# A change to a kernel

A Trainium2 kernel in Tile for eight cores. Each change is traced through the code before it is run; then its result is given, and at the end why.

## The inputs

From the reference program:

~~~python
D_MODEL = 1024
BATCH = 1
SEQ = 256
DEPTH = 2
D_MIX = D_MODEL
N_MIXERS = 4
D_GROUP = D_MIX // N_MIXERS
HEADS_PER_MIXER = 4
HEAD_DIM = D_GROUP // HEADS_PER_MIXER
POOL_WINDOWS = (2, 4, 8, 16)
CONV_WIDTH = 3
CHUNK = 128
D_FF = 2816
D_IN = D_GROUP * 7
SPLITS = tuple(D_GROUP * i for i in (1, 2, 3, 4, 5, 6))
ALPHA = (2 * DEPTH) ** 0.25
BETA = (8 * DEPTH) ** -0.25
LN_EPS = 1e-5
kernel_name = "hybrid_headgroup_fourier_pool_conv_gmlp_encoder"
_drawn_inputs = setup_float32
def setup_float32(seed: int = 0) -> dict:
    key = jax.random.key(0)
    ks = jax.random.split(key, 24)
    L = DEPTH
    def nrm(k, shape, scale):
        return jax.random.normal(k, shape, jnp.float32) * scale
    return {
        "x": nrm(ks[0], (BATCH, SEQ, D_MODEL), 1.0),
        "ffn1_w_gate": nrm(ks[1], (L, D_MODEL, D_FF), D_MODEL ** -0.5),
        "ffn1_w_up": nrm(ks[2], (L, D_MODEL, D_FF), D_MODEL ** -0.5),
        "ffn1_w_down": nrm(ks[3], (L, D_FF, D_MODEL), BETA * D_FF ** -0.5),
        "ln1_g": 1.0 + nrm(ks[4], (L, D_MODEL), 0.05),
        "ln1_b": nrm(ks[5], (L, D_MODEL), 0.02),
        "mix_w_in": nrm(ks[6], (L, D_MODEL, D_IN), D_MODEL ** -0.5),
        "pool_w": nrm(ks[7], (L, HEADS_PER_MIXER, HEAD_DIM, HEAD_DIM), HEAD_DIM ** -0.5),
        "pool_scale": 1.0 + nrm(ks[8], (L, D_GROUP), 0.1),
        "conv_w": nrm(ks[9], (L, CONV_WIDTH, D_GROUP), CONV_WIDTH ** -0.5),
        "gmlp_ln_g": 1.0 + nrm(ks[10], (L, D_GROUP), 0.05),
        "gmlp_ln_b": nrm(ks[11], (L, D_GROUP), 0.02),
        "gmlp_w_s": nrm(ks[12], (L, HEADS_PER_MIXER, CHUNK, CHUNK), CHUNK ** -0.5),
        "gmlp_b_s": 1.0 + nrm(ks[13], (L, HEADS_PER_MIXER, CHUNK), 0.02),
        "mix_w_out": nrm(ks[14], (L, D_MIX, D_MODEL), BETA * D_MIX ** -0.5),
        "ln2_g": 1.0 + nrm(ks[15], (L, D_MODEL), 0.05),
        "ln2_b": nrm(ks[16], (L, D_MODEL), 0.02),
        "ffn2_w_gate": nrm(ks[17], (L, D_MODEL, D_FF), D_MODEL ** -0.5),
        "ffn2_w_up": nrm(ks[18], (L, D_MODEL, D_FF), D_MODEL ** -0.5),
        "ffn2_w_down": nrm(ks[19], (L, D_FF, D_MODEL), BETA * D_FF ** -0.5),
        "ln3_g": 1.0 + nrm(ks[20], (L, D_MODEL), 0.05),
        "ln3_b": nrm(ks[21], (L, D_MODEL), 0.02),
    }
def setup_float32(seed=0):
    import zlib
    import numpy as np
    out = dict(_drawn_inputs(seed))
    spreads = {}
    factors = {'pool_scale': 10.966, 'gmlp_ln_g': 17.499, 'gmlp_ln_b': 43.366, 'gmlp_b_s': 22.001}
    for name, (base, spread) in spreads.items():
        noise = np.random.default_rng([zlib.crc32(name.encode()), seed]).standard_normal(out[name].shape)
        drawn = base * np.exp(spread * noise) if base else spread * noise
        out[name] = __import__('jax').numpy.asarray(drawn.astype(out[name].dtype))
    for name, factor in factors.items():
        out[name] = (out[name] * factor).astype(out[name].dtype)
    return out
def setup_inputs():
    return {k: jnp.asarray(v).astype(jnp.bfloat16) for k, v in setup_float32(0).items()}
~~~

## The kernel

This version passes the check below. Parts that the changes do not touch are left out, as marked.

~~~python
import numpy as np
import ml_dtypes
from concourse import mybir
import concourse.bass as bass
BF = mybir.dt.bfloat16
F32 = mybir.dt.float32
AF = mybir.ActivationFunctionType
ALU = mybir.AluOpType
ENG = mybir.EngineType
DEPTH = 2
D = 1024
FF = 352
FT = ((0, 128), (128, 128), (256, 96))
ALPHA = (2 * DEPTH) ** 0.25
EPS = 1e-5
GROUP = [list(range(8))]
NB = 6
YSPLIT = {(0, 1): 64, (1, 0): 64, (3, 1): 64, (4, 0): 64, (5, 1): 64}
ZSPLIT = {(1, 0): 64, (4, 0): 64}
def input_shard_spec():
    ax = ("core_a", "core_b", "hbm")
    return {
        "ffn1_w_gate": (None, None, ax),
        "ffn1_w_up": (None, None, ax),
        "ffn1_w_down": (None, ax, None),
        "ffn2_w_gate": (None, None, ax),
        "ffn2_w_up": (None, None, ax),
        "ffn2_w_down": (None, ax, None),
    }
def _tables():
# ... lines 31 to 48 left out
    for r in range(8):
        for j in range(3):
            for l in range(DEPTH):
                for q in range(2):
                    own[r, (2 * j + q) * 16 + l * 8 + r, 4 * j + 2 * l + q] = 1
    return dft_seq, dft_head, np.stack(bands).astype(bf), own.astype(bf)
def kernel(tc, ins, outs):
    nc = tc.nc
    V, A, G, PE, SP = nc.vector, nc.scalar, nc.gpsimd, nc.tensor, nc.sync
# ... lines 58 to 71 left out
    LNS = ("ln1", "ln2", "ln3")
    with tc.sbuf_pool(name="w", bufs=1) as wp, tc.sbuf_pool(name="xb", bufs=1) as xp, \
            tc.sbuf_pool(name="tmp", bufs=2) as tp, tc.psum_pool(name="ps", bufs=1) as pp:
        def T(shape, dt, name):
            return wp.tile(shape, dt, name=name)
        def psum(shape, dt, tag, bufs, name):
            return pp.tile(shape, dt, tag=tag, bufs=bufs, name=name)
        def gu_bank(shape, name, dt=F32):
            return psum(shape, dt, "gu", 3, name)
        def misc_bank(shape, name, dt=F32):
            return psum(shape, dt, "misc", 3, name)
        state = {"anchor": None}
        def load(dst, src):
            ins_ = SP.dma_start(out=dst, in_=src)
            if state["anchor"] is not None:
                tc.add_manual_dep(
                    ins_.ins, state["anchor"].ins.name,
                    mybir.DependencyInfo(mybir.DependencyClass.Sync, mybir.DependencyReason.DATA), reason="pace")
            return ins_
        identb = T([128, 128], BF, "identb")
        xn = T([128, 2, D], BF, "xn")
        A.dma_start(out=identb[:], in_=identb_d[:, :])
        SP.dma_start(out=xn[:, 0, :], in_=x_in[0, 0:128, :])
        SP.dma_start(out=xn[:, 1, :], in_=x_in[0, 128:256, :])
# ... lines 96 to 99 left out
        wd = [T([128, 3, D], BF, f"wd{i}") for i in range(4)]
        def ffn_loads(i):
            l, nm = i // 2, ("ffn1", "ffn2")[i % 2]
            g = ins[nm + "_w_gate"][l].rearrange("(k p) f -> p k f", p=128)
            u = ins[nm + "_w_up"][l].rearrange("(k p) f -> p k f", p=128)
            dn = ins[nm + "_w_down"][l]
            r = []
            for k in range(0, 8, 2):
                r.append(lambda k=k: load(wg[i][:, k:k + 2, :], g[:, k:k + 2, :]))
                r.append(lambda k=k: load(wu[i][:, k:k + 2, :], u[:, k:k + 2, :]))
            r.append(lambda: load(wd[i][:, 0, :], dn[0:128, :]))
            r.append(lambda: load(wd[i][:, 1, :], dn[128:256, :]))
            r.append(lambda: load(wd[i][0:96, 2, :], dn[256:352, :]))
            return r
        wap = [T([128, 8, 128], BF, f"wap{l}") for l in range(DEPTH)]
        wnf = [T([128, 8 * 352 + 32], BF, f"wn{l}") for l in range(DEPTH)]
        wn = [t[:, 0:8 * 352].rearrange("p (k f) -> p k f", k=8) for t in wnf]
# ... lines 117 to 132 left out
        def mix_loads(l):
            wi = ins["mix_w_in"][l].rearrange("(k p) c -> p k c", p=128)
            wo_d = ins["mix_w_out"][l].rearrange("(m r) d -> m r d", m=4)
            r = []
            r.append(lambda: load(wap[l][:, :, 0:64], wi[:, :, bass.ds(grp * 64, 64)]))
            r.append(lambda: load(wap[l][:, :, 64:128], wi[:, :, bass.ds(grp * 64 + 256, 64)]))
            for q in range(4):
                r.append(lambda q=q: load(wt[l][:, :, 32 * q:32 * q + 32], wi[:, :, bass.ds(pid * 32 + 256 * (q + 2), 32)]))
            for k in range(0, 8, 4):
                r.append(lambda k=k: load(wn[l][:, k:k + 4, 96:352], wi[:, k:k + 4, 1536:1792]))
            for p, m in enumerate((2, 0, 1, 3)):
                r.append(lambda p=p, m=m: load(wo[l][32 * p:32 * p + 32, :],
                                               wo_d[m:m + 1, bass.ds(pid * 32, 32), :].rearrange("o r d -> (o r) d")))
            return r
        warm = T([128, 512], BF, "warm")
        V.memset(warm[:], 0.0)
        ones_b = T([128, 1], BF, "ones_b")
        V.memset(ones_b[:], 1.0 / D)
        e_bs = T([128, 128], BF, "e_bs")
        V.memset(e_bs[:], 0.0)
        V.memset(e_bs[0:1, 96:128], 1.0)
        mhalf = T([128, 1], F32, "mhalf")
        V.memset(mhalf[:], -0.5)
        epsln = T([128, 1], F32, "epsln")
        V.memset(epsln[:], EPS / ALPHA ** 2)
        own_bc = T([96, 2, 128], BF, "own_bc")
        lm = [T([128, 128], BF, f"lm{h}") for h in range(2)]
        for h in range(2):
            V.memset(lm[h][:], 0.0)
            V.memset(lm[h][:, 3:4], 1.0)
        qall = [T([128, 416], BF, f"qall{h}") for h in range(2)]
        vn = [T([128, 128], BF, f"vn{h}") for h in range(2)]
        zc = T([128, 258], BF, "zc")
        gbx = T([128, 6, 2, 8], BF, "gbx")
        selx = T([96, 6, 128], BF, "selx")
        corrx = T([128, 6, 128], BF, "corrx")
        cctm = T([128, 4, 2, 128], BF, "cct")
        cct = [cctm[:, t] for t in range(3)]
        for t in (fold[0], bse):
            G.memset(t[:], 0.0)
        small = []
        for i, nm in enumerate(LNS):
            for j, q in enumerate(("g", "b")):
                small.append((lnr[(2 * i + j) * 16:(2 * i + j) * 16 + 16, :], ins[f"{nm}_{q}"].rearrange("l (k p) -> (l k) p", p=128)))
        small.append((ownsel[:], own_sel[bass.ds(gpid, 1), :, :].rearrange("o r c -> (o r) c")))
        small.append((fold[0][0:64, 0:64], dft_head[bass.ds(gpar, 1), :, :].rearrange("o c j -> (o c) j")))
        small.append((pw[64:128, :, :], ins["pool_w"][:, bass.ds(ggrp, 1), :, bass.ds(gpar * 32, 32)].rearrange("l o c j -> (o c) l j")))
        small.append((psc[64:128, :, :], ins["pool_scale"][None, :, bass.ds(gpid * 32, 32)].to_broadcast([64, DEPTH, 32])))
        for dst, src in small:
            G.dma_start(out=dst, in_=src)
        V.memset(selx[:], 0.0)
        for t in wnf:
            V.memset(t[:, 8 * 352:], 0.0)
        for t in (*wgf, *wuf):
            V.memset(t[:, 8 * FF:8 * FF + 32], 0.0)
        for t in (fold[1], *convd, *qall, *vn, zc, cctm):
            G.memset(t[:], 0.0)
        ml0, ml1 = mix_loads(0), mix_loads(1)
        big = ffn_loads(0) + ml0[:2] + ml0[6:8]
        for i, f in enumerate(big):
            f()
        late = []
        late.append((wsr[:], ins["gmlp_w_s"][:, bass.ds(grp, 1), :, :].rearrange("l o q k -> (o q) l k")))
        late.append((cw[32:64, :, :], ins["conv_w"][:, :, bass.ds(pid * 32, 32)].rearrange("l k c -> c l k")))
        late.append((bse[0:1, :, :], ins["gmlp_b_s"][:, bass.ds(grp, 1), :].rearrange("l o q -> o l q")))
        late.append((gmg[:], ins["gmlp_ln_g"][None, :, bass.ds(pid * 32, 32)].to_broadcast([128, DEPTH, 32])))
        late.append((gmb[:], ins["gmlp_ln_b"][None, :, bass.ds(pid * 32, 32)].to_broadcast([128, DEPTH, 32])))
        queue = ml0[2:6] + [lambda d=d: load(*d) for d in late]
        queue += [lambda: load(dseq[:], dft_seq[:, :].rearrange("(t p) c -> p t c", p=128)),
                 lambda: load(band[:], bands[bass.ds(grp, 1), :, :].rearrange("o (t p) c -> p (o t) c", p=128))]
        queue += ml0[8:] + ffn_loads(1)
        f2 = ffn_loads(2)
        f3 = ffn_loads(3)
        queue += f2 + ml1[:8] + f3[:6] + ml1[8:] + f3[6:]
        def pace(anchor, n):
            state["anchor"] = anchor
            for _ in range(n):
                if queue:
                    queue.pop(0)()
        corrg = [T([128, 2, 384], BF, f"corrg{i}") for i in range(2)]
        corrm = T([128, 512], BF, "corrm")
        lnown = T([128, 12], F32, "lnown")
        def bufs(shape, dt, nm):
            return [[xp.tile(shape, dt, name=f"{nm}{b}{h}") for h in range(2)] for b in range(NB)]
        def two(shape, dt, nm):
            t = [[xp.tile(shape, dt, name=f"{nm}{b}{h}") for h in range(2)] for b in range(2)]
            return [t[b % 2] for b in range(NB)]
        def cut(t, n):
            return [(t[:, 8 * c:8 * c + 8 * n].rearrange("p (r f) -> p r f", r=8), c, n) for c in range(0, 128, n)]
        ysend, yrecv = two([128, 8 * 128], BF, "ys"), bufs([128, 8 * 128], BF, "yr")
        zsend = two([128, 128], BF, "zs")
        zbuf = bufs([128, 8 * 128], BF, "zr")
        ypieces = {(b, h): (cut(ysend[b][h], YSPLIT.get((b, h), 128)), cut(yrecv[b][h], YSPLIT.get((b, h), 128)))
                   for b in range(NB) for h in range(2)}
        zpieces = {(b, h): cut(zbuf[b][h], ZSPLIT.get((b, h), 128)) for b in range(NB) for h in range(2)}
        zrecv = [[zbuf[b][h][:].rearrange("p (r f) -> p r f", r=8) for h in range(2)] for b in range(NB)]
        ssend, srecv = two([128, 2], F32, "ss"), bufs([128, 8, 2], F32, "sr")
        ends = [(0, 0, 128), (1, 0, 128)]
        osend = [xp.tile([n, 128], BF, name=f"os{i}") for i, (h, c, n) in enumerate(ends)]
        orecv = [xp.tile([n, 8, 128], BF, name=f"or{i}") for i, (h, c, n) in enumerate(ends)]
        esend = [xp.tile([n, 2], F32, name=f"es{i}") for i, (h, c, n) in enumerate(ends)]
        erecv = [xp.tile([n, 8, 2], F32, name=f"er{i}") for i, (h, c, n) in enumerate(ends)]
        shared = [t[:] for g_ in (yrecv, zbuf[:NB - 1], srecv[:NB - 1], [orecv, erecv]) for r in g_ for t in r]
        xt0 = xp.tile([128, 8, 256], BF, name="xt0")
        xres = [[xp.tile([128, 128], BF, name=f"xres{p}{h}") for h in range(2)] for p in range(2)]
        rows = [[xp.tile([128, 128], BF, name=f"rows{p}{h}") for h in range(2)] for p in range(2)]
        rbc = [[xp.tile([128, 128], BF, name=f"rbc{p}{h}") for h in range(2)] for p in range(2)]
        rs = [xp.tile([128, 1], F32, name=f"rs{h}") for h in range(2)]
        rsb = [xp.tile([128, 1], BF, name=f"rsb{h}") for h in range(2)]
        epsv = [xp.tile([128, 1], F32, name=f"epsv{h}") for h in range(2)]
        with tc.collective(replica_groups=GROUP, shared_outs=shared, sems=45) as cc, \
                tc.manual_schedule(engines={ENG.PE, ENG.DVE, ENG.Activation, ENG.Pool}):
            sem_i = [0]
            def exchange(dst, src, **kw):
                s = cc.sems[sem_i[0]]
                sem_i[0] += 1
                inc = cc.remote_dma_broadcast_einops(dst, src, remote_sem=s, **kw)
                cc.wait_inc(s, inc, acquire=[dst])
            def all_gather(dst, src):
                exchange(dst, src, repeat="R p f -> S p R f")
            def all_to_all(dst, src):
                exchange(dst, src, rearrange="R p S f -> S p R f")
            def warm_up(n):
                w = misc_bank([128, 512], "wps")
                for i in range(n):
                    PE.matmul(w[:], warm[:, 0:128], warm[:], start=True, stop=True)
            def initial():
                for h in range(2):
                    for kk in range(0, 8, 4):
                        t = misc_bank([128, 4, 128], "tps", BF)
                        for k in range(4):
                            PE.transpose(t[:, k, :], xn[:, h, (kk + k) * 128:(kk + k + 1) * 128], identb[:])
                        if kk:
                            A.activation(xt0[:, kk:kk + 4, 128 * h:128 * h + 128], t[:], AF.Copy)
                        else:
                            V.tensor_copy(xt0[:, kk:kk + 4, 128 * h:128 * h + 128], t[:])
            def prep_own():
                for h in range(2):
                    V.tensor_copy(xres[1][h][:].rearrange("p (o t) -> p o t", o=1), xt0[:, bass.ds(vpid, 1), 128 * h:128 * h + 128])
            def prep_lnown():
                o = misc_bank([128, 12], "ops")
                PE.matmul(o[:], lnr[:], ownsel[:], start=True, stop=True)
                V.tensor_copy(lnown[:], o[:])
            def prep_ln():
                t = gu_bank([128, 96], "tps", BF)
                PE.transpose(t[:], lnr[:], identb[0:96, 0:96])
                tv = t[:].rearrange("p (j q l k) -> p j l q k", j=3, q=2, l=DEPTH)
                for l in range(DEPTH):
                    V.tensor_copy(gbx[:, 3 * l:3 * l + 3, :, :], tv[:, :, l])
                V.tensor_copy(selx[:, 0:5, 2:4], ownsel[:, 0:10].rearrange("p (a q) -> p a q", q=2))
                for q in range(2):
                    V.tensor_copy(own_bc[:, q, :], ownsel[:, 10 + q:11 + q].to_broadcast([96, 128]))
            def prep_corrx():
                for a0, n in ((0, 4), (4, 2)):
                    t = misc_bank([128, 4, 128], "cps")
                    for a in range(n):
                        PE.matmul(t[:, a, :], selx[:, a0 + a, :], lnr[:], start=True, stop=True)
                    A.activation(corrx[:, a0:a0 + n, :], t[:, 0:n, :], AF.Copy)
            def prep_mix_small(l):
                if l:
                    G.tensor_copy(fold[l][0:64, 0:64], fold[0][0:64, 0:64])
                G.tensor_tensor(fold[l][64:128, 64:96], pw[64:128, l, :], psc[64:128, l, :], ALU.mult)
            def prep_mix_conv(l):
                cwf = tp.tile([64, 3], F32, name="cwf")
                if l:
                    G.tensor_copy(cwf[32:64, :], cw[32:64, l, :])
                else:
                    A.activation(cwf[32:64, :], cw[32:64, l, :], AF.Copy)
                for k in range(3):
                    if l:
                        G.tensor_scalar(convd[l][32:64, k, 0:32], identb[32:64, 32:64], cwf[32:64, k:k + 1], None, ALU.mult)
                    else:
                        A.activation(convd[l][32:64, k, 0:32], identb[32:64, 32:64], AF.Copy, scale=cwf[32:64, k:k + 1])
            class Fold:
                def __init__(self, l, bank):
                    self.l, self.bank = l, bank
                def t(self, kk):
                    t = self.bank([128, 4, 128], "tps", dt=BF)
                    for k in range(4):
                        PE.transpose(t[:, k, :], wap[self.l][:, kk + k, :], identb[:])
                    self.w = tp.tile([128, 4, 128], BF, name="wapt")
                    A.activation(self.w[:], t[:], AF.Copy)
                def m(self, kk):
                    f = self.bank([128, 4, 96], "fps")
                    for k in range(4):
                        PE.matmul(f[:, k, :], self.w[:, k, :], fold[self.l][:], start=True, stop=True)
                    if self.l == 0 and kk:
                        V.tensor_copy(wn[self.l][:, kk:kk + 4, 0:96], f[:])
                    else:
                        A.activation(wn[self.l][:, kk:kk + 4, 0:96], f[:], AF.Copy)
            def prep_mix_ws(l):
                t = misc_bank([128, 128], "tps", BF)
                PE.transpose(t[:], wsr[:, l, :], identb[:])
                A.activation(wst[l][:], t[:], AF.Copy)
            def y_bank(shape, name):
                return psum(shape, F32, "y", 2, name)
            def down_send(b, h, lhs, rhs, nk, scale, order, banks, mid=None, pre=None):
                src, dst = ypieces[b, h]
                ys = [[banks[2 * i + q]([128, 4, n], "yps") for q in range(2)] for i, (_, c, n) in enumerate(src)]
                first = None
                for k, i in order:
                    if mid is not None and k == nk - 1:
                        mid()
                        mid = None
                    _, c, n = src[i]
                    for q in range(2):
                        for d in range(4):
                            m = PE.matmul(ys[i][q][:, d, :], lhs(k, 4 * q + d), rhs(k)[:, c:c + n], start=(k == 0 and d == 0), stop=(k == nk - 1 and d == 3))
                            first = first or m
                if pre is not None:
                    pre()
                for i, (v, c, n) in enumerate(src):
                    V.tensor_scalar(v[:, 0:4, :], ys[i][0][:], scale, None, ALU.mult)
                    A.activation(v[:, 4:8, :], ys[i][1][:], AF.Copy, scale=scale)
                    all_to_all(dst[i][0], v)
                return first
            class Red:
                def __init__(self, b, h, j, l, corr_prev, end=None):
                    self.b, self.h, self.j, self.l, self.cp, self.end = b, h, j, l, corr_prev, end
                    self.c, self.n = (0, 128) if end is None else ends[end][1:]
                    self.pairs = {}
                def pair(self):
                    for v, c, n in ypieces[self.b, self.h][1]:
                        t = tp.tile([128, 4, n], BF, name=f"pair{n}")
                        V.tensor_tensor(t[:], v[:, 0:4, :], v[:, 4:8, :], ALU.add)
                        self.pairs[c] = t
                def sums(self, send=True, moments=True):
                    b, h, p = self.b, self.h, (self.b + 1) % 2
                    self.z, first = [], None
                    for _, c0, n0 in (zpieces[b, h] if self.end is None else ypieces[b, h][1]):
                        z = misc_bank([128, n0], "zps")
                        m = PE.matmul(z[:], identb[:], xres[p][h][:, c0:c0 + n0], start=True, stop=False)
                        first = first or m
                        if self.cp is not None:
                            PE.matmul(z[:], corrx[:, self.cp, :], rows[p][h][:, c0:c0 + n0], start=False, stop=False)
                        ys = [(v, c, n) for v, c, n in ypieces[b, h][1] if c0 <= c < c0 + n0]
                        for v, c, n in ys:
                            v, m = (self.pairs[c], 4) if c in self.pairs else (v, 8)
                            for r in range(m):
                                PE.matmul(z[:, c - c0:c - c0 + n], identb[:], v[:, r, :], start=False, stop=(r == m - 1 and c + n == c0 + n0))
                        self.z.append((z, c0, n0))
                        if self.end is None:
                            A.activation(zsend[b][h][:, c0:c0 + n0], z[:], AF.Copy, scale=lnown[:, self.col():self.col() + 1])
                    self.zb = tp.tile([128, 2, 128], BF, name="zb")
                    if send:
                        self.send()
                    if moments:
                        self.moments()
                    return first
                def col(self):
                    return 4 * self.j + 2 * self.l
                def moments(self):
                    for z, c, n in self.z:
                        A.activation(self.zb[:, 0, c:c + n], z[:], AF.Copy)
                        A.activation(self.zb[:, 1, c:c + n], z[:], AF.Square)
                        if self.end is not None:
                            A.activation(zsend[self.b][self.h][:, c:c + n], z[:], AF.Copy, scale=lnown[:, self.col():self.col() + 1])
                def send(self):
                    b, h = self.b, self.h
                    if self.end is None:
                        for v, c, n in zpieces[b, h]:
                            all_gather(v, zsend[b][h][:, c:c + n])
                def stats(self):
                    b, h, c, n = self.b, self.h, self.c, self.n
                    snd, rcv = (ssend[b][h], srecv[b][h]) if self.end is None else (esend[self.end], erecv[self.end])
                    s = misc_bank([n, 2], "sps")
                    for i in range(2):
                        PE.matmul(s[:, i:i + 1], self.zb[:, i, c:c + n], ones_b[:], start=True, stop=True)
                    V.tensor_copy(snd[:], s[:])
                    all_gather(rcv[:], snd[:])
            def chain_steps(b, h):
                st = tp.tile([128, 2], F32, name="st")
                V.tensor_reduce(st[:], srecv[b][h][:].rearrange("p r s -> p s r"), mybir.AxisListType.X, ALU.add)
                yield
                msq = tp.tile([128, 1], F32, name="msq")
                V.scalar_tensor_tensor(msq[:], st[:, 0:1], st[:, 0:1], epsln[:], ALU.mult, ALU.subtract)
                yield
                var = tp.tile([128, 1], F32, name="var")
# ... lines 411 to 419 left out
            def run(*gens):
                gens = list(gens)
                while gens:
                    gens = [g for g in gens if next(g, gens) is not gens]
            def chain(b, h):
                run(chain_steps(b, h))
            def chain_bc(b, h, act=False):
                p = b % 2
                t = misc_bank([128, 128], "bps")
                first = PE.matmul(t[:], lm[h][:], identb[:], start=True, stop=True)
                A.activation(rows[p][h][:], t[:], AF.Copy)
                t = misc_bank([128, 128], "bps")
                PE.matmul(t[:], rsb[h][:].to_broadcast([128, 128]), identb[:], start=True, stop=True)
                if act:
                    A.activation(rbc[p][h][:], t[:], AF.Copy)
                else:
                    V.tensor_copy(rbc[p][h][:], t[:])
                return first
            def residual(b, h):
                p = b % 2
                V.tensor_tensor(xres[p][h][:], zsend[b][h][:], rbc[p][h][:], ALU.mult)
            class Ffn:
                def __init__(self, b, i):
                    self.b, self.i, self.g, self.ht, self.e = b, i, {}, {}, {}
                def mm(self, h, t, j, ps=None):
                    f0, fn = FT[t]
                    zs = zpieces[self.b - 1, h]
                    ps = range(len(zs)) if ps is None else ps
                    if (h, t) not in self.g:
                        self.g[h, t] = gu_bank([128, 2, 128], "gps")
                    g, w = self.g[h, t], (wgf, wuf)[j][self.i]
                    first = None
                    for i in ps:
                        z, c, n = zs[i]
                        for k in range(8):
                            m = PE.matmul(g[:, j, c:c + n], w[:, k * FF + f0:k * FF + f0 + 128], z[:, k, :], start=(i == 0 and j == 0 and k == 0), stop=False)
                            first = first or m
                    return first
                def gu(self, h, t, ps=None):
                    m = self.mm(h, t, 0, ps)
                    self.mm(h, t, 1, ps)
                    return m
                def corr_mm(self, t, bank=misc_bank):
                    f0 = FT[t][0]
                    c = bank([128, 2, 2], "gbps")
                    first = None
                    for j, w in enumerate((wgf, wuf)):
                        for k in range(8):
                            m = PE.matmul(c[:, j, :], w[self.i][:, k * FF + f0:k * FF + f0 + 128], gbx[:, self.b - 1, :, k], start=(j == 0 and k == 0), stop=(j == 1 and k == 7))
                            first = first or m
                    V.tensor_copy(cct[t][:, :, 0:2], c[:])
                    return first
                def corr_t(self, t0, n):
                    c = psum([128, 2, 2, 128], F32, "y", 2, "cps")
                    for t in range(n):
                        for j in range(2):
                            PE.matmul(c[:, j, t, :], cct[t0 + t][:, j, :], identb[:], start=(t == 0 and j == 0), stop=(t == n - 1 and j == 1))
                    A.activation(corrg[self.b % 2][:, :, 128 * t0:128 * (t0 + n)].rearrange("p j (t c) -> p j t c", c=128), c[:, :, 0:n, :], AF.Copy)
                def prep_corr(self):
                    for t in range(3):
                        self.corr_mm(t)
                    self.corr_t(0, 2)
                    self.corr_t(2, 1)
                def corr(self, h, t):
                    f0, fn = FT[t]
                    p = (self.b - 1) % 2
                    for j in range(2):
                        PE.matmul(self.g[h, t][:, j, :], corrg[self.b % 2][:, j, 128 * t:128 * t + 128], rows[p][h][:], start=False, stop=(j == 1))
                def ep(self, h, t):
                    f0, fn = FT[t]
                    p = (self.b - 1) % 2
                    if h not in self.ht:
                        self.ht[h] = tp.tile([128, 3, 128], BF, name="ht")
                    g = self.g.pop((h, t))
                    tg = tp.tile([128, 128], BF, name=f"tg{t}")
                    tu = tp.tile([128, 128], BF, name=f"tu{t}")
                    sg = tp.tile([128, 128], BF, name=f"sg{t}")
# ... lines 497 to 500 left out
                def ht_(self, h, t):
                    fn = FT[t][1]
                    tu, sg = self.e.pop(t)
                    V.tensor_tensor(self.ht[h][0:fn, t, :], tu[0:fn, :], sg[0:fn, :], ALU.mult)
                def first_gu(self, h, ks):
                    i = self.i
                    if ks[0] == 0:
                        self.g[h] = [(misc_bank if h else gu_bank)([128, 2, 128], "gps0") for _ in range(3)]
                    for t, (f0, fn) in enumerate(FT):
                        for j in range(2):
                            for k in ks:
                                PE.matmul(self.g[h][t][0:fn, j, :], wg[i][:, k, f0:f0 + fn] if j == 0 else wu[i][:, k, f0:f0 + fn],
                                          xt0[:, k, 128 * h:128 * h + 128], start=(k == 0 and j == 0), stop=(k == 7 and j == 1))
                def first_ep(self, h):
                    ht = tp.tile([128, 3, 128], BF, name="ht")
                    self.ht[h] = ht
                    for t, (f0, fn) in enumerate(FT):
                        sg = tp.tile([128, 128], BF, name=f"sg{t}")
                        g = self.g[h][t]
                        A.activation(sg[0:fn, :], g[0:fn, 0, :], AF.Silu)
                        V.tensor_tensor(ht[0:fn, t, :], g[0:fn, 1, :], sg[0:fn, :], ALU.mult)
                def down(self, h, mid=None, pre=None):
                    ht, i = self.ht[h], self.i
                    if self.b == 0 and h:
                        order, banks = tuple((k, i) for i in range(2) for k in range(3)), (gu_bank, gu_bank, y_bank, y_bank)
                    elif (self.b, h) in YSPLIT:
                        order, banks = ((0, 0), (0, 1), (1, 0), (2, 0), (1, 1), (2, 1)), (y_bank, y_bank, gu_bank, gu_bank)
                    else:
                        order, banks = ((0, 0), (1, 0), (2, 0)), (y_bank, y_bank)
                    return down_send(self.b, h, lambda k, d: wd[i][0:FT[k][1], k, d * 128:(d + 1) * 128],
                                     lambda k: ht[0:FT[k][1], k, :], 3, 0.5 / ALPHA, order, banks, mid, pre)
# ... lines 532 to 567 left out
                def second_half(self, red, n1, n2, mid):
# ... lines 569 to 583 left out
                    self.corr(1, 2)
                    red.sums(moments=False)
                    self.ep(1, 2)
                    red.moments()
                    self.ht_(1, 2)
                    pace(self.down(1, mid=lambda: (mid[1](), red.stats())), n2)
                    residual(p, 1)
                def half(self, h, red, n1, n2, mid=(), pre=None):
                    mid = list(mid)
                    def between():
                        if mid:
                            mid.pop(0)()
                    split = len(zpieces[self.b - 1, h]) > 1
                    if (h, 0) in self.g:
                        pace(self.mm(h, 0, 1), n1)
                    else:
                        pace(self.gu(h, 0, (0,)), n1)
                        chain(self.b - 1, h)
                    if pre is not None:
# ... lines 603 to 623 left out
                    if red is not None:
                        red.sums(moments=False)
                    self.ep(h, 2)
                    if red is not None:
# ... lines 628 to 631 left out
                    if h == 0:
                        self.mm(1, 0, 0)
                        c1 = chain_steps(self.b - 1, 1)
                        for _ in range(4):
                            next(c1)
                    pace(self.down(h, mid=red.stats if red is not None else None), n2)
                    if c1 is not None:
                        run(c1)
                    residual(self.b - 1, h)
            class Mix:
                def __init__(self, b, l):
                    self.b, self.l, self.cc = b, l, None
                    self.n, self.t, self.gbu, self.y, self.yt, self.bst, self.mv, self.fv, self.hs, self.vt = ({} for _ in range(10))
                def projt(self, h, ks=range(8)):
                    l, z = self.l, zrecv[self.b - 1][h]
                    if ks[0]:
                        t = self.t[h]
                    else:
                        t = gu_bank([128, 128], "tpp") if h == 0 else psum([128, 128], F32, "y", 2, "tpp")
                    first = None
                    for k in ks:
                        m = PE.matmul(t[:], wt[l][:, k, :], z[:, k, :], start=(k == 0), stop=False)
                        first = first or m
                    self.t[h] = t
                    return first
                def prep_corr(self, ts=range(4), bank=misc_bank):
                    l = self.l
                    if self.cc is None:
                        self.cc, self.left = bank([128, 4, 2], "gbps"), 32
                    c = self.cc
                    for t in ts:
                        for k in range(8):
                            w = wt[l][:, k, :] if t == 0 else wnf[l][:, k * 352 + 128 * (t - 1):k * 352 + 128 * t]
                            PE.matmul(c[:, t, :], w, gbx[:, self.b - 1, :, k], start=(self.left == 32), stop=(self.left == 1))
                            self.left -= 1
                    return c
                def prep_corr_e(self, c):
                    V.tensor_copy(cctm[:, :, 0, 0:2], c[:])
                def prep_corr_t(self):
                    c = misc_bank([128, 4, 128], "cps")
                    for t in range(4):
                        PE.matmul(c[:, t, :], cctm[:, t, 0, :], identb[:], start=(t == 0), stop=(t == 3))
                    A.activation(corrm[:], c[:], AF.Copy)
                def projn(self, h, ks=range(8)):
                    l, z = self.l, zrecv[self.b - 1][h]
                    n = gu_bank([128, 352], "nps") if ks[0] == 0 else self.n[h]
                    first = None
                    for k in ks:
                        m = PE.matmul(n[:], z[:, k, :], wn[l][:, k, :], start=(k == 0), stop=False)
                        first = first or m
                    self.n[h] = n
                    return first
                def ep_n(self, h):
                    p = (self.b - 1) % 2
                    PE.matmul(self.n[h][:], rows[p][h][:], corrm[:, 128:480], start=False, stop=True)
                def ep_t(self, h):
                    p = (self.b - 1) % 2
                    PE.matmul(self.t[h][:], corrm[:, 0:128], rows[p][h][:], start=False, stop=True)
                def stat(self, h):
                    n = self.n[h]
                    self.bst[h] = tp.tile([128, 6], F32, name="bst")
                    V.bn_stats(self.bst[h][:], n[:, 96:352])
                def fpool(self, h):
                    n = self.n[h]
                    A.activation(qall[h][:, 32:416].rearrange("p (a c) -> p a c", c=128)[:, :, 0:32],
                                 n[:, 0:96].rearrange("p (a c) -> p a c", c=32), AF.Copy, scale=rs[h][:])
                def aggr(self, h):
                    self.mv[h] = tp.tile([128, 2], F32, name="mv")
                    V.bn_aggr(self.mv[h][:], self.bst[h][:])
                def norm(self, h):
                    ve = tp.tile([128, 1], F32, name="ve")
                    V.tensor_tensor(ve[:], self.mv[h][:, 1:2], epsv[h][:], ALU.add)
                    self.fv[h] = tp.tile([128, 1], F32, name="fv")
                    G.tensor_tensor(self.fv[h][:], ve[:], mhalf[:], ALU.pow)
                def gates(self, h):
                    p = (self.b - 1) % 2
                    tt = tp.tile([128, 128], BF, name=f"tt{h}")
                    V.tensor_tensor(tt[:], self.t.pop(h)[:], rbc[p][h][:], ALU.mult)
                    self.hs[h] = tp.tile([64, 128], BF, name="hs")
                    A.activation(self.hs[h][32:64, :], tt[64:96, :], AF.Copy)
                    self.gbu[h] = tt
                def val(self, h):
                    l, n = self.l, self.n.pop(h)
                    self.vt[h] = tp.tile([128, 32], F32, name="vt")
                    V.scalar_tensor_tensor(self.vt[h][:], n[:, bass.ds(vpid * 32 + 96, 32)], self.mv[h][:, 0:1], gmg[:, l, :], ALU.subtract, ALU.mult)
                def conv(self, h):
                    V.tensor_tensor(zc[32:64, 1 + 128 * h:129 + 128 * h], self.gbu[h][32:64, :], self.hs[h][32:64, :], ALU.mult)
                def vnorm(self, h):
                    V.scalar_tensor_tensor(vn[h][:, 96:128], self.vt[h][:], self.fv[h][:], gmb[:, self.l, :], ALU.mult, ALU.add)
                def ones(self, h):
                    for q in (32, 64):
                        A.activation(self.gbu[h][q:q + 32, :], warm[q:q + 32, 0:128], AF.Copy, bias=1.0)
                def fill_bank(self, late=False):
                    self.fb = gu_bank([128, 512], "fps2") if late else psum([128, 512], F32, "y", 2, "fps2")
                def fill(self, n):
                    for i in range(n):
                        PE.matmul(self.fb[:], warm[:, 0:128], warm[:], start=True, stop=True)
                def out_a(self, h, s):
                    l = self.l
                    c = slice(128 * h, 128 * h + 128)
                    if s == 0:
                        self.y[h] = misc_bank([128, 128], "yp")
                        PE.matmul(self.y[h][:], e_bs[:], bse[:, l, :], start=True, stop=False)
                    y = self.y[h]
                    PE.matmul(y[:], qall[s][:, 0:128], dseq[:, s, 128 * h:128 * h + 128], start=False, stop=False)
                    PE.matmul(y[:], qall[s][:, 128:256], dseq[:, s, 256 + 128 * h:384 + 128 * h], start=False, stop=False)
                    PE.matmul(y[:], qall[s][:, 224:352], band[:, s, c], start=False, stop=False)
                def out_b(self, h):
                    l, y = self.l, self.y[h]
                    for k in range(3):
                        PE.matmul(y[:], convd[l][:, k, :], zc[:, k + 128 * h:k + 128 * h + 128], start=False, stop=False)
                    PE.matmul(y[:], vn[h][:], wst[l][:], start=False, stop=True)
                    yt = tp.tile([128, 128], BF, name="yt")
                    V.tensor_tensor(yt[:], y[:], self.gbu[h][:], ALU.mult)
                    self.yt[h] = yt
                def down(self, h):
                    l, yt = self.l, self.yt[h]
                    n = len(ypieces[self.b, h][0])
                    return down_send(self.b, h, lambda k, d: wo[l][:, d * 128:(d + 1) * 128], lambda k: yt[:], 1, 1.0 / ALPHA,
                                     [(0, i) for i in range(n)], (gu_bank, misc_bank) if h else (y_bank, y_bank, gu_bank, gu_bank))
            warm_up(5)
            initial()
            prep_own()
            f0 = Ffn(0, 0)
            f0.first_gu(0, (0, 1))
            f0.first_gu(1, (0, 1))
            f0.first_gu(0, (2, 3))
            f0.first_gu(1, (2, 3))
            f0.first_gu(0, (4, 5))
            f0.first_gu(0, (6, 7))
            f0.first_ep(0)
            f0.first_gu(1, (4, 5))
            f0.first_gu(1, (6, 7))
            f0.first_ep(1)
            prep_mix_small(0)
            f0.down(0)
            pace(f0.down(1), 2)
            prep_lnown()
            fd = Fold(0, misc_bank)
            fd.t(0)
            prep_ln()
            r0, pend = Red(0, 0, 0, 0, None), Red(0, 1, 0, 0, None)
            mx = Mix(1, 0)
            pace(r0.sums(), 7)
            fd.m(0)
            fd.t(4)
            mx.prep_corr((2,), gu_bank)
            r0.stats()
            pend.sums(False)
            pend.send()
            fd.m(4)
            mx.prep_corr((3,))
            mx.prep_corr((1,))
            b = 1
            for l in range(DEPTH):
                if l:
                    mx = Mix(b, l)
                c0, c1 = chain_steps(b - 1, 0), chain_steps(b - 1, 1)
                if l:
                    cc_ = mx.prep_corr()
                    pace(mx.projt(0), 4)
                    next(c0)
                    mx.prep_corr_e(cc_)
                    run(c0)
                    mx.prep_corr_t()
                    pend.sums()
                    mx.projn(0, range(5))
                    pend.stats()
                    chain_bc(b - 1, 0)
                    mx.projn(0, range(5, 8))
                    mx.fill_bank()
                    mx.ep_n(0)
                    mx.ep_t(0)
                    pace(mx.projn(1), 6)
                    for _ in range(3):
                        next(c1)
                    mx.stat(0)
                    mx.fpool(0)
                    next(c1)
                    mx.aggr(0)
                    run(c1)
                    mx.norm(0)
                    mx.projt(1, range(4))
                    chain_bc(b - 1, 1)
                    mx.projt(1, range(4, 8))
                    mx.gates(0)
                    mx.val(0)
                    mx.ep_n(1)
                    mx.ep_t(1)
                    mx.stat(1)
                    mx.fpool(1)
                    mx.gates(1)
                    mx.aggr(1)
                    mx.conv(0)
                    mx.norm(1)
                    mx.vnorm(0)
                    mx.ones(0)
                else:
                    mx.projn(0, range(1))
                    pace(mx.projn(0, range(1, 3)), 9)
                    next(c0)
                    pend.stats()
                    mx.projn(0, range(3, 8))
                    prep_mix_conv(0)
                    next(c0)
                    next(c0)
                    mx.prep_corr_e(mx.prep_corr((0,)))
                    prep_mix_ws(0)
                    mx.prep_corr_t()
# ... lines 841 to 846 left out
                    mx.fill_bank()
                    pace(mx.projt(0), 3)
                    run(c1)
                    chain_bc(b - 1, 0)
                    pace(mx.projn(1, range(3, 5)), 2)
                    mx.ep_n(0)
                    mx.stat(0)
# ... lines 854 to 883 left out
                mx.out_b(1)
                mx.down(0)
                mx.down(1)
                if not l:
                    prep_corrx()
# ... lines 889 to 897 left out
                if not l:
                    f.corr_mm(0, y_bank)
                ra.sums()
                f.corr_mm(1, y_bank)
                rb.sums(False)
                ra.stats()
                rb.send()
                f.corr_mm(2, y_bank)
                if not l:
                    prep_mix_small(1)
                b += 1
                pend = None
                prev = DEPTH + l
                blocks = [(2 * l + 1, 2, l)]
                if l + 1 < DEPTH:
                    blocks.append((2 * l + 2, 0, l + 1))
                for n, (i, j, ll) in enumerate(blocks):
                    last = i == 3
                    extra = [] if n else [lambda: f.corr_t(0, 2), lambda: f.corr_t(2, 1)]
                    if len(blocks) > 1 and n == 1:
                        fd = Fold(l + 1, misc_bank)
                        extra = [lambda: fd.t(0), lambda: fd.m(0), lambda: fd.t(4), lambda: (fd.m(4), prep_mix_ws(l + 1))]
                    if n:
                        f.first_half(2, 6, extra, pend)
                    else:
                        f.half(0, None, 8, 2, extra[:2], rb.stats)
                    red = Red(b, 0, j, ll, prev, 0 if last else None)
                    if n:
                        f.second_half(red, 5, 0, extra[2:])
                    else:
                        f.half(1, red, 4, 0, extra[2:])
                    pend = Red(b, 1, j, ll, prev, 1 if last else None)
                    prev = DEPTH * j + ll
                    b += 1
                    if n + 1 < len(blocks):
                        f = Ffn(b, blocks[n + 1][0])
            gb_bc = xp.tile([128, 2, 128], F32, name="gb_bc")
# ... lines 935 to 938 left out
            def finish(e):
                h, c, n = ends[e]
                zt = gu_bank([n, 128], "ops")
                PE.matmul(zt[:], zsend[NB - 1][h][:, c:c + n], identb[:], start=True, stop=True)
                yield
                st = tp.tile([128, 2], F32, name="st")
                V.tensor_reduce(st[0:n, :], erecv[e][:].rearrange("p r s -> p s r"), mybir.AxisListType.X, ALU.add)
                yield
                msq = tp.tile([128, 1], F32, name="msq")
                V.scalar_tensor_tensor(msq[0:n, :], st[0:n, 0:1], st[0:n, 0:1], epsln[0:n, :], ALU.mult, ALU.subtract)
                yield
                var = tp.tile([128, 1], F32, name="var")
                V.tensor_tensor(var[0:n, :], st[0:n, 1:2], msq[0:n, :], ALU.subtract)
                rstd = tp.tile([128, 1], F32, name="rstd")
                G.tensor_tensor(rstd[0:n, :], var[0:n, :], mhalf[0:n, :], ALU.pow)
                nm = tp.tile([128, 1], F32, name="nm")
                V.tensor_scalar(nm[0:n, :], st[0:n, 0:1], -1.0, None, ALU.mult)
                yield
                w = tp.tile([128, 128], F32, name="wl")
# ... lines 958 to 960 left out
            def gather_out(e, c, n):
                all_gather(orecv[e][c:c + n], osend[e][c:c + n])
# ... lines 963 to 965 left out
            mx.fill(3)
            pend.sums()
            pend.stats()
            run(finish(1))
            for e, c, n in ((0, 0, 128), (1, 0, 64), (1, 64, 64)):
# ... lines 971 to 974 left out
~~~

## The check

Each version is built for the chip and then run in the instruction-level simulator with its race detector on. The run must end, and the outputs must be finite and agree with the reference within bounds. A version can fail by a data race, a semaphore race, a deadlock, NaN or inf, wrong values, a read of memory that it has not written, or a refusal by the build. The simulator fills memory that was never written with NaN and refuses most reads of bytes that still belong to an earlier tile. Tile gives a tile its slot at its first write; tiles of one tag take their slots in the order in which the code first writes them, while other ready work may be reordered; a deadlock over slots is found when the kernel is built. The race detector takes semaphore waits and drains, with what follows from them, as order. Queue order serves between TensorE's matmuls and transposes, except in the row-tile case below; on another engine it does not order a compute instruction's write after an earlier compute instruction's read, whatever the distance. It also counts as data races, when nothing orders them, two engines on one PSUM bank and 32-partition quadrant, reads included; two matmuls from different row tiles of one tiling mode into one bank and quadrant; and two Pool instructions in which different Q7 cores both read or both write the same 16 partitions, the cores being counted from each operand's start partition. A wait on an engine's compute instruction covers its earlier compute instructions. Most reads of SBUF or PSUM bytes last written under another tensor's name are refused, padding included.

## Change 1, to the kernel above

~~~diff
--- before.py
+++ after.py
@@ -188,7 +188,7 @@
         for t in (fold[1], *convd, *qall, *vn, zc, cctm):
             G.memset(t[:], 0.0)
         ml0, ml1 = mix_loads(0), mix_loads(1)
-        big = ffn_loads(0) + ml0[:2] + ml0[6:8]
+        big = ffn_loads(0) + ml0[:2] + ml0[6:8] + ml0[2:3]
         for i, f in enumerate(big):
             f()
         late = []
@@ -197,7 +197,7 @@
         late.append((bse[0:1, :, :], ins["gmlp_b_s"][:, bass.ds(grp, 1), :].rearrange("l o q -> o l q")))
         late.append((gmg[:], ins["gmlp_ln_g"][None, :, bass.ds(pid * 32, 32)].to_broadcast([128, DEPTH, 32])))
         late.append((gmb[:], ins["gmlp_ln_b"][None, :, bass.ds(pid * 32, 32)].to_broadcast([128, DEPTH, 32])))
-        queue = ml0[2:6] + [lambda d=d: load(*d) for d in late]
+        queue = ml0[3:6] + [lambda d=d: load(*d) for d in late]
         queue += [lambda: load(dseq[:], dft_seq[:, :].rearrange("(t p) c -> p t c", p=128)),
                  lambda: load(band[:], bands[bass.ds(grp, 1), :, :].rearrange("o (t p) c -> p (o t) c", p=128))]
         queue += ml0[8:] + ffn_loads(1)
@@ -308,15 +308,18 @@
                     self.l, self.bank = l, bank
                 def t(self, kk):
                     t = self.bank([128, 4, 128], "tps", dt=BF)
+                    first = None
                     for k in range(4):
-                        PE.transpose(t[:, k, :], wap[self.l][:, kk + k, :], identb[:])
+                        m = PE.transpose(t[:, k, :], wap[self.l][:, kk + k, :], identb[:])
+                        first = first or m
                     self.w = tp.tile([128, 4, 128], BF, name="wapt")
                     A.activation(self.w[:], t[:], AF.Copy)
+                    return first
                 def m(self, kk):
                     f = self.bank([128, 4, 96], "fps")
                     for k in range(4):
                         PE.matmul(f[:, k, :], self.w[:, k, :], fold[self.l][:], start=True, stop=True)
-                    if self.l == 0 and kk:
+                    if self.l == 0:
                         V.tensor_copy(wn[self.l][:, kk:kk + 4, 0:96], f[:])
                     else:
                         A.activation(wn[self.l][:, kk:kk + 4, 0:96], f[:], AF.Copy)
@@ -765,23 +768,22 @@
             f0.first_ep(1)
             prep_mix_small(0)
             f0.down(0)
-            pace(f0.down(1), 2)
+            f0.down(1)
             prep_lnown()
             fd = Fold(0, misc_bank)
-            fd.t(0)
+            pace(fd.t(0), 2)
             prep_ln()
             r0, pend = Red(0, 0, 0, 0, None), Red(0, 1, 0, 0, None)
             mx = Mix(1, 0)
-            pace(r0.sums(), 7)
+            r0.sums()
             fd.m(0)
             fd.t(4)
+            pace(pend.sums(False), 6)
+            r0.stats()
+            pend.send()
             mx.prep_corr((2,), gu_bank)
-            r0.stats()
-            pend.sums(False)
-            pend.send()
             fd.m(4)
-            mx.prep_corr((3,))
-            mx.prep_corr((1,))
+            mx.prep_corr((3, 1))
             b = 1
             for l in range(DEPTH):
                 if l:
~~~

### Trace

1. The hunks in order, without judgement.
 - `big` gains `ml0[2:3]`: the load of `wt[0][:, :, 0:32]` is issued directly on SP, with no anchor.
 - `queue` starts at `ml0[3:6]` instead of `ml0[2:6]`.
 - `Fold.t` returns its first transpose.
 - `Fold.m` uses `V.tensor_copy` for both `kk` of layer 0. The write to `wn[0][:, 0:4, 0:96]` moves from ACT to DVE.
 - In the main sequence, pacing moves from `f0.down(1)` (2) and `r0.sums()` (7) to `fd.t(0)` (2) and `pend.sums(False)` (6).
 - `pend.sums(False)` now stands before `r0.stats()`, touching misc banks, tag `zb` and `zsend[0][1]`.
 - `mx.prep_corr((2,), gu_bank)` moves behind `pend.send()`, and `(3,)` and `(1,)` merge into `(3, 1)`.

2. Loads: is one lost or doubled? The list `ml0` has 2 `wap` loads (0, 1), 4 `wt` loads (2 to 5), 2 `wn` loads (6, 7) and 4 `wo` loads (8 to 11). After the change `big` takes 0, 1, 6, 7 and 2, and `queue` takes 3 to 5 and then `ml0[8:]`. Each appears once. The early load writes a fresh tile from an input, with the same `pid` slice as before, and `state["anchor"]` is None at that moment, so `load` skips the manual dependency. No earlier printed reader of `wt[0]` exists.

3. Does any consumer now precede its load in program order? Before, 2 + 7 = 9 queue entries were popped ahead of `b = 1`. Now it is 1 direct, plus 2, plus 6, again 9. The first two are `ml0[3]` and `ml0[4]`. The next six are `ml0[5]`, `wsr`, `cw`, `bse`, `gmg` and `gmb`. Their printed readers are `prep_mix_conv(0)`, `prep_mix_ws(0)`, `prep_mix_ws(l + 1)`, `mx.prep_corr((0,))`, `projt`, `out_a`, `val` and `vnorm`, all inside the loop over `l`. The call `pace(mx.projn(0, range(1, 3)), 9)` then pops exactly the entries it popped before. The load of `bse[0:1]` follows `G.memset` of `bse` in the code, an overlap that Tile tracks.

4. Can the new anchors form a cycle? `fd.t(0)`'s first transpose reads `wap[0]`, loaded by `ml0[0:2]` in `big`, which has no anchor. The loads tied to it write `wt[0]`, which neither `fd.t` nor anything before it on PE reads. `pend.sums(False)` returns the matmul on `identb` and `xres[1][1]`. PE reaches it after `r0.sums`, which needs the exchange into `yrecv[0][0]`. That exchange depends on `ysend`, `ht`, `wd[0]` and `xt0`, none of them among the paced loads. Every edge points backward. If `PE.transpose` returned nothing, the anchor would be None and the loads merely unpaced. If it returns an instruction as `matmul` does, `.ins.name` exists. Neither case changes data.

5. Misc banks, three buffers: does the new order wait on itself? The first writes from `prep_lnown` on are, in order: `ops`, `tps` of t(0), `zps` of r0, `fps` of m(0), `tps` of t(4), `zps` of pend, `sps` of `r0.stats`, `fps` of m(4).
 - `zps` of pend gets a bank at the latest once r0's z is released. Its readers are the `zsend` activation and the two `zb` activations, all issued in `r0.sums()`, since `moments` stays True.
 - `sps` gets one at the latest once `fps` of m(0) is released as well. Its reader is the DVE copy, issued within `fd.m(0)`.
 - `fps` of m(4) gets one at the latest once `tps` of t(4) is released as well, by the ACT copy in `fd.t(4)`.
 Each release is earlier in program order, on an engine whose own earlier instructions wait only on earlier work. No deadlock.

6. Gu banks: `f0.down(1)` takes two gu and two y banks (`YSPLIT` (0, 1) = 64), `prep_ln` takes one gu, and `prep_corr((2,))` takes the next. What moved ahead of it (`pend.sums`, `r0.stats`) uses `misc_bank` only, so the gu order is unchanged.

7. `zb` has two buffers. r0's `zb` is written in `r0.sums` and pend's in `pend.sums(False)`, and only then does `r0.stats` read `self.zb` of r0. Is it overwritten? Two live tiles need two slots and `tp` has `bufs=2`. r0's slot is asked for again only by a later `Red`, after `r0.stats`. The predecessor of pend's slot does not exist, because r0 is the first `Red`. Closed.

8. `self.w` in `Fold`: `fd.m(0)` still runs before `fd.t(4)` replaces it, and `fd.m(4)` comes after. Tag `wapt` has two slots.

9. Are the corrections computed from written weights? For t = 2 the slice is `k*352+128 : k*352+256`, inside the loaded columns 96 to 352, so it needs no Fold output. For t = 3 the slice is `k*352+256 : k*352+384`, which includes columns 0 to 31 of block k+1. Those come from both `fd.m(0)` and `fd.m(4)`. For k = 7 it ends at 2848 > 2816, in the 32 columns of padding zeroed by `V.memset(t[:, 8 * 352:], 0.0)`. For t = 1 the slice is 0 to 128, Fold output plus loaded columns. Both t = 3 and t = 1 stand after `fd.m(4)`. `gbx` comes from `prep_ln`, earlier.

10. The accumulation group over that bank: `left` goes 32 to 24 on t = 2, to 8 over (3, 1), and to 0 on `(0,)` later. `start` fires once, at the first matmul, and `stop` once, at `left == 1`. By the Trainium skill's PSUM page a start clears bits over the whole bank, and later matmuls without it overwrite where bits are clear. The four `t` columns are disjoint, so one start serves them all. The matmuls of `fd.m(4)` with `start=True` go to a different, misc bank, since two live tiles never share one. The default bank argument of the merged call is unused, because `self.cc` is already set.

11. `Fold.m` on DVE: the source is one fp32 PSUM tile, the destination bf16 SBUF. VectorE may read PSUM, and the narrow-write rule concerns PSUM outputs only. There is one tensor input. The writer of `wn[0][:, 0:4, 0:96]` is now DVE, and the readers are PE matmuls from `prep_corr((3, 1))` and `projn`, cross-engine reads for which Tile emits the wait. The loads of columns 96 to 352 are disjoint. PE fills bank f before DVE reads it, again a tracked dependency, and ACT no longer touches that bank.

12. Remote exchanges: semaphores are numbered by `sem_i` at the call. Old order: r0 z gather, r0 stats gather, pend z gather. `pend.sums(False)` sends nothing, so the new order is the same, on the same indices. `pend.send()` reads `zsend[0][1]`, written in `pend.sums(False)`. `ssend[0][0]` is written in `r0.stats`, and `pend.stats` uses `ssend[0][1]`. No count changes.

13. `pend.sums` moved earlier: are its inputs ready in program order? `xres[1][1]` comes from `prep_own`, both `yrecv[0][1]` pieces from `f0.down(1)` with their `wait_inc`, and `lnown` from `prep_lnown`. All precede it. `cp` is None, so `rows` is not read.

14. Lines 841 to 846 are left out and may use misc banks. The set of live tiles at `b = 1` is the same as before: the `cc` gu bank and pend's `zb`.

15. Weighing: no step found a fault. The riskiest new access is `r0.stats` reading its `zb` after pend has written another tile of the tag, closed by `name="tmp", bufs=2`. Next is the read by t = 3 of the following block's Fold columns, closed by `fd.m(4)` standing before `mx.prep_corr((3, 1))`. The arithmetic is unchanged apart from which engine copies fp32 to bf16. The forecast is that the check passes.

Verdict before the run: it passes the check (chance of passing: 94 in 100).

### Result

The version passed the check.

## Why change 1 passed

A near version read memory that it had not written, or went out of bounds:

~~~text
concourse.bass_interp.WorkerFailure: Worker process crashed during simulation: 1 (exit code 1), 2 (exit code 1), 3 (exit code 1), 5 (exit code 1), 6 (exit code 1), 7 (exit code 1), 8 (exit code 1)
Worker 1 raised RuntimeError: Attempt to read data for sbuf tensor wn0_131 (id: 22) accessed memory that's partially uninitialized
(The other workers' errors are in this exception's `raised`, and on stderr.)
~~~

From that version to this one:

~~~diff
--- before.py
+++ after.py
@@ -782,7 +782,7 @@
             r0.stats()
             pend.send()
-            mx.prep_corr((2, 3), gu_bank)
+            mx.prep_corr((2,), gu_bank)
             fd.m(4)
-            mx.prep_corr((1,))
+            mx.prep_corr((3, 1))
             b = 1
             for l in range(DEPTH):
~~~

The easiest place to break was `mx.prep_corr`. Its weight slice for `t` is `wnf[l][:, k * 352 + 128 * (t - 1):k * 352 + 128 * t]`, over blocks only 352 columns wide. For `t = 3` it covers columns 256 to 383, so the last 32 fall in columns 0 to 31 of block k+1. Those are not loaded; `Fold.m` writes them: blocks 1 to 3 in `fd.m(0)`, blocks 4 to 7 in `fd.m(4)`. For k = 7 they are the zeroed padding.

This version calls `mx.prep_corr((2,), gu_bank)` before `fd.m(4)` and `mx.prep_corr((3, 1))` after it. For `t = 2` the slice is columns 128 to 255, all within the loaded 96 to 351. For `t = 1` it starts at column 0, and both Folds are done by then.

The near version had `mx.prep_corr((2, 3), gu_bank)` ahead of `fd.m(4)`. For k = 3 to 6 its matmuls then read unwritten columns of blocks 4 to 7. The message says so: `wn0_131` "partially uninitialized", which fits loaded columns beside missing Fold columns. The check refuses most reads of memory that was not written, and the message reports such a read. Tile tracks dependencies as the code is traced, so a read waits only for writes that come earlier in the code, and a later writer gives it no wait.

On a chip. No chip run of this version is shown, and a pass in the simulator leaves that open.

The trace in hindsight. The forecast was right. Step 9 decided it: it found that the `t = 3` slice spills into the next block's Fold columns and that `fd.m(4)` stands first, which is exactly where the near version failed. Step 15 ranked this read second, after `zb`. Recounted: 2 + 7 = 9 loads before, 1 + 2 + 6 = 9 now; `left` goes 32, 24, 8, 0; the k = 7 slice ends at 2848. Step 14 rested on left-out lines, and step 4 left open what `PE.transpose` returns. The pass shows that neither breaks the check, though not which value is returned.

To carry over. When preparation matmuls are moved around the writes that fill a packed weight tile, compute each slice's first and last column against the block width. A 128-column slice that starts at column 256 of a 352-column block also reads the first 32 columns of the next block, so their writer must come earlier in the code.
